# A change to a kernel

A Trainium2 kernel in raw Bass. Each change is traced through the code before it is run; then its result is given, and at the end why.

## The inputs

From the reference program:

~~~python
D_MODEL = 1024
BATCH = 1
SEQ = 512
DEPTH = 2
CHUNK = 64
N_MEM = 256
HEAD_DIM = 64
N_HEADS = D_MODEL // HEAD_DIM
DECAY_LORA = 64
AAA_LORA = 64
GATE_LORA = 128
GN_EPS = 64e-5
N_MIX = 6
SB_BLOCK = 128
X_HEADS = 4
X_HEAD_DIM = D_MODEL // X_HEADS
N_GROUPS = 4
EXPERTS_PER_GROUP = 8
TOP_K = 2
D_EXPERT = 256
NORM_EPS = 1e-6
N_RWKV = (DEPTH + 1) // 2
N_SB = DEPTH // 2
kernel_name = "rwkv7_stickbreak_memx_hmoe_trunk"
_drawn_inputs = setup_inputs
def setup_inputs(seed: int = 0) -> dict:
    key = jax.random.key(seed)
    ks = iter(jax.random.split(key, 48))
    f32 = jnp.float32
    C, H, N = D_MODEL, N_HEADS, HEAD_DIM
    G, E, F = N_GROUPS, EXPERTS_PER_GROUP, D_EXPERT
    def nrm(shape, scale):
        return jax.random.normal(next(ks), shape, f32) * scale
    def gain(shape):
        return 1.0 + nrm(shape, 0.02)
    return {
        "x": nrm((BATCH, SEQ, C), 1.0),
        "mem": nrm((BATCH, N_MEM, C), 1.0),
        "norm_mix": gain((DEPTH, C)),
        "norm_cross": gain((DEPTH, C)),
        "norm_ffn": gain((DEPTH, C)),
        "norm_mem": gain((C,)),
        "norm_final": gain((C,)),
        "rw_mix": jax.random.uniform(next(ks), (N_RWKV, N_MIX, C), f32),
        "rw_wr": nrm((N_RWKV, C, C), C ** -0.5),
        "rw_wk": nrm((N_RWKV, C, C), C ** -0.5),
        "rw_wv": nrm((N_RWKV, C, C), C ** -0.5),
        "rw_w0": jax.random.uniform(next(ks), (N_RWKV, C), f32, -2.5, 1.0),
        "rw_w1": nrm((N_RWKV, C, DECAY_LORA), C ** -0.5),
        "rw_w2": nrm((N_RWKV, DECAY_LORA, C), 0.5 * DECAY_LORA ** -0.5),
        "rw_a0": nrm((N_RWKV, C), 0.5),
        "rw_a1": nrm((N_RWKV, C, AAA_LORA), C ** -0.5),
        "rw_a2": nrm((N_RWKV, AAA_LORA, C), 0.5 * AAA_LORA ** -0.5),
        "rw_g1": nrm((N_RWKV, C, GATE_LORA), C ** -0.5),
        "rw_g2": nrm((N_RWKV, GATE_LORA, C), GATE_LORA ** -0.5),
        "rw_kk": 1.0 + nrm((N_RWKV, C), 0.1),
        "rw_ka": 1.0 + nrm((N_RWKV, C), 0.1),
        "rw_rk": nrm((N_RWKV, H, N), 0.1),
        "rw_lnx_w": gain((N_RWKV, C)),
        "rw_lnx_b": nrm((N_RWKV, C), 0.02),
        "rw_wo": nrm((N_RWKV, C, C), C ** -0.5),
        "sb_wqkv": nrm((N_SB, C, 3 * C), C ** -0.5),
        "sb_wo": nrm((N_SB, C, C), C ** -0.5),
        "xa_wq": nrm((DEPTH, C, C), C ** -0.5),
        "xa_wkv": nrm((C, 2 * C), C ** -0.5),
        "xa_wo": nrm((DEPTH, C, C), C ** -0.5),
        "moe_wg": nrm((DEPTH, C, G), C ** -0.5),
        "moe_bg": nrm((DEPTH, G), 0.01),
        "moe_we": nrm((DEPTH, C, G * E), C ** -0.5),
        "moe_be": nrm((DEPTH, G * E), 0.01),
        "moe_w1": nrm((DEPTH, G, E, C, F), C ** -0.5),
        "moe_w3": nrm((DEPTH, G, E, C, F), C ** -0.5),
        "moe_w2": nrm((DEPTH, G, E, F, C), F ** -0.5),
    }
def setup_inputs(seed=0):
    import zlib
    import numpy as np
    out = dict(_drawn_inputs(seed))
    spreads = {}
    factors = {'norm_cross': 5.488, 'norm_final': 7.486, 'moe_bg': 3.335, 'moe_be': 4.36}
    for name, (base, spread) in spreads.items():
        noise = np.random.default_rng([zlib.crc32(name.encode()), seed]).standard_normal(out[name].shape)
        drawn = base * np.exp(spread * noise) if base else spread * noise
        out[name] = __import__('jax').numpy.asarray(drawn.astype(out[name].dtype))
    for name, factor in factors.items():
        out[name] = (out[name] * factor).astype(out[name].dtype)
    return out
~~~

## The kernel

This version passes the check below. Parts that the changes do not touch are left out, as marked.

~~~python
from contextlib import ExitStack
import concourse.bass as bass
from concourse import mybir
F32 = mybir.dt.float32
I32 = mybir.dt.int32
ALU = mybir.AluOpType
ACT = mybir.ActivationFunctionType
AX = mybir.AxisListType
P = 128
C = 1024
T = 512
NT = T // P
KC = C // P
NPAIR = KC
HD = 64
CH = 64
NCH = T // CH
# ... lines 18 to 28 left out
DECAY_C = float(2.718281828459045 ** -0.5)
# ... lines 30 to 41 left out
FIRST, OWNER = {}, []
for _name, _n, _eng in PLAN:
    FIRST[_name] = len(OWNER)
    OWNER += [_eng[_g % len(_eng)] for _g in range(_n)]
NBANK = 4
def groups_done(g):
    return OWNER[:g + 1].count(OWNER[g])
UNITS = ["wr", "wr", "wk", "wk", "wv", "wv",
# ... lines 50 to 87 left out
def trunk(nc, A, out, scratch):
    ctx = ExitStack()
    with ctx:
# ... lines 91 to 93 left out
        def S(name):
            if name not in sems:
                sems[name] = ctx.enter_context(nc.semaphore(name))
            return sems[name]
        def gate(eng):
            eng.nop().then_inc(S("gates"), 1)
        PS = ctx.enter_context(nc.psum_tensor("PS", [P, 8, 512], F32))
# ... lines 101 to 117 left out
        def at(k1024, shape):
            n = 1
            for s in shape:
                n *= s
            o = int(k1024 * 1024)
            assert o + n <= ARENA, (o, n)
            return split(arena[:, o:o + n], shape)
        def split(v, shape):
            if len(shape) == 1:
                return v
            names = "abcd"[:len(shape)]
            return v.rearrange(f"p ({' '.join(names)}) -> p {' '.join(names)}",
                               **{names[j]: shape[j] for j in range(len(shape))})
        K_ = at(0, [KC, T])
        R_ = at(4, [KC, T])
        V_ = at(8, [KC, T])
# ... lines 134 to 137 left out
        KK = at(12, [KC, T])
        SG = at(16, [KC, T])
        AS = at(20, [KC, T])
        l1 = at(28, [KC, 256])
        w2s = at(30, [C])
# ... lines 143 to 149 stand in the diff
        one_ka = sb("one_ka", [P, KC])
        hones = sb("hones", [P, P])
        masks = sb("masks", [P, 5, P])
        U16s, U64s, U64i, L16s, Loff = [masks[:, n, :] for n in range(5)]
        ident2 = sb("ident2", [P, HD])
        PC = sb("PC", [P, NCH])
        gn_eps = sb("gn_eps", [P, 1])
        hW = h[:, :, :].rearrange("p t c -> p (t c)")
        S_ = hW[:, 0:512]
        Pe = hW[:, 512:1024]
        Pp = hW[:, 1024:1536]
        Pi = hW[:, 1536:2048]
# ... lines 162 to 169 stand in the diff
        K2 = at(27, [T])
        RK = at(27.5, [T])
        Bt = at(28, [NT, P])
# ... lines 173 to 175 left out
        GT = at(30, [NCH, P])
        Hs = at(31, [NCH, P])
        dPC = at(33.5, [NCH, HD])
# ... lines 179 to 181 left out
        def mat(slot, hh):
            o = (2 * slot + hh) * 512
            return split(ringW[:, o:o + 512], [NT, P])
# ... lines 185 to 224 left out
        def load_units(sp, u0, u1):
            for u in range(u0, u1):
                if u >= RING:
                    sp.wait_ge(S("proj_filled"), unit_last_group(u - RING) + 1)
# ... lines 229 to 233 left out
        def loads_first(sp):
            for t in range(NT):
                sp.dma_start(h[:, t, :], A["x"][0, P * t:P * t + P, :]).then_inc(S(f"x_in{t}"), 16)
            for n, g in enumerate([A["norm_mix"][0], A["norm_cross"][0], A["norm_ffn"][0], A["norm_mix"][1],
                                   A["norm_cross"][1], A["norm_ffn"][1], A["norm_mem"]]):
                sp.dma_start(gainT[:, n, :], g.rearrange("(p k) -> p k", k=KC)).then_inc(S("small_in"), 16)
            sp.dma_start(mixT[:, :, :], A["rw_mix"][0].rearrange("i (p k) -> p i k", k=KC)).then_inc(S("small_in"), 16)
            for n, g in enumerate([A["rw_w0"][0], A["rw_a0"][0], A["rw_kk"][0], A["rw_ka"][0]]):
                sp.dma_start(prow[8 * n:8 * n + 8, :], ldnat(g)).then_inc(S("small_in"), 16)
            sp.dma_start(prow[32:40, :], A["rw_rk"][0].rearrange("(j a) n -> j (a n)", a=2)).then_inc(S("small_in"), 16)
            for n, g in enumerate([A["rw_lnx_w"][0], A["rw_lnx_b"][0]]):
                sp.dma_start(prow[40 + 8 * n:48 + 8 * n, :], ldnat(g)).then_inc(S("small_in"), 16)
            sp.dma_start(l1[:, :, 0:64], src8(A["rw_w1"][0])).then_inc(S("small_in"), 16)
# ... lines 247 to 253 stand in the diff
            sp.wait_ge(S("filled"), NPAIR * NFILL)
            for t in range(NT):
                sp.dma_start(h[:, t, :], A["x"][0, P * t:P * t + P, :]).then_inc(S("x_again"), 16)
            for m in range(M // P):
                sp.dma_start(mem_rows[:, m, :], A["mem"][0, P * m:P * m + P, :]).then_inc(S("mem_in"), 16)
        def bcast(v):
# ... lines 260 to 265 stand in the diff
                pool.affine_select(out=v, in_=v, compare_op=op, fill=fill, base=base, pattern=pattern,
                                   channel_multiplier=cm).then_inc(S("const_step"), 1)
# ... lines 268 to 270 left out
            for m, v in ((ident, 0.0), (ident2, 0.0), (ones, 1.0), (hones, 1.0), (U16s, 1.0), (U64s, 1.0),
# ... lines 272 to 275 left out
            sel(ident2[:, :], ALU.not_equal, 1.0, 0, [[-1, HD]], 1)
            sel(ident2[:, :], ALU.not_equal, 1.0, -HD, [[-1, HD]], 1)
# ... lines 278 to 281 left out
            blocks(hones, HD)
            blocks(U16s, 16)
            sel(U16s[:, :], ALU.is_gt, 0.0, 0, [[1, P]], -1)
            blocks(U64s, CH)
            sel(U64s[:, :], ALU.is_gt, 0.0, 0, [[1, P]], -1)
            blocks(U64i, CH)
            sel(U64i[:, :], ALU.is_ge, 0.0, 0, [[1, P]], -1)
            blocks(L16s, 16)
            sel(L16s[:, :], ALU.is_gt, 0.0, 0, [[-1, P]], 1)
            blocks(Loff, CH)
            sel(Loff[:, :], ALU.is_gt, 0.0, 0, [[-1, P]], 1)
            pool.wait_ge(S("const_step"), n[0])
            pool.tensor_tensor(Loff[:, :], Loff[:, :], L16s[:, :], ALU.subtract).then_inc(S("const_ready"), 1)
        NORMS = [("mix0", NT), ("mem", M // P), ("cross0", NT), ("ffn0", NT), ("mix1", NT), ("cross1", NT),
                 ("ffn1", NT), ("final", NT)]
        NIDX = {n: j for j, (n, _) in enumerate(NORMS)}
        TILE0 = {n: sum(c for _, c in NORMS[:j]) for j, (n, _) in enumerate(NORMS)}
        TPOSE0 = {n: KC * j for j, (n, _) in enumerate(NORMS)}
        GAIN = {"mix0": 0, "cross0": 1, "ffn0": 2, "mix1": 3, "cross1": 4, "ffn1": 5, "mem": 6}
        def norm_act(act, name, src, tn, tile_ready):
# ... lines 302 to 307 left out
            act.activation(rms[:, 0:nt], rms[:, 0:nt], ACT.Sqrt).then_inc(S("norm_root"), 1)
        def norm_vec(vec, name, src, tn):
            nt = dict(NORMS)[name]
            vec.wait_ge(S("norm_squares"), TILE0[name] + nt)
            vec.tensor_scalar(rms[:, 0:nt], sumsq[:, 0:nt], 1.0 / C, EPS, ALU.mult, ALU.add)\
                .then_inc(S("norm_mean"), 1)
            vec.wait_ge(S("norm_root"), NIDX[name] + 1)
            vec.reciprocal(rstd[:, 0:nt], rms[:, 0:nt]).then_inc(S("norm_recip"), 1)
# ... lines 316 to 330 left out
        def xT_evac(eng, name, dst, which):
            nt = dict(NORMS)[name]
            for k in range(which, KC, 2):
# ... lines 334 to 336 left out
                if which == 0:
                    eng.activation(dst[:, k, 0:nt * P], PS[:, 6 + n % 2, 0:nt * P], ACT.Copy, scale=g)\
                        .then_inc(S("xT_act"), 1)
                else:
                    eng.tensor_scalar(dst[:, k, 0:nt * P], PS[:, 6 + n % 2, 0:nt * P], g, None, ALU.mult)\
# ... lines 342 to 345 left out
        def bank_free(pe, g):
            if g >= NBANK:
                pe.wait_ge(S("proj_out_" + OWNER[g - NBANK]), groups_done(g - NBANK))
        def group_out(eng, g):
            eng.wait_ge(S("proj_filled"), g + 1)
# ... lines 351 to 358 stand in the diff
                    unit_arrived(pe, u)
                bank_free(pe, g)
                for k in range(KC):
                    if j == 0:
                        ready(pe, k)
                    ins = pe.matmul(PS[:, g % NBANK, 0:n], ring[:, u % RING, k, P * (j % 4):P * (j % 4) + P],
                                    xt[:, k, 0:n], start=(k == 0), stop=(k == KC - 1))
                ins.then_inc(S("proj_filled"), 1)
        def project_tok(pe, g0, u0, xt, ready, tiles=NT):
            for half in range(2):
                unit_arrived(pe, u0 + half)
                for t in range(tiles):
                    g = g0 + tiles * half + t
                    bank_free(pe, g)
                    for k in range(KC):
                        if half == 0 and t == 0:
                            ready(pe, k)
# ... lines 376 to 383 stand in the diff
                for t in range(tiles):
                    act.activation(dst[:, t, 512 * half:512 * half + 512], group_out(act, g0 + tiles * half + t),
                                   ACT.Copy).then_inc(S("proj_out_A"), 1)
        def add_to_h(vec, g0, ready=None):
            for half in range(2):
                for t in range(NT):
                    if ready and half == 0:
                        ready(vec, t)
                    v = h[:, t, 512 * half:512 * half + 512]
                    vec.tensor_tensor(v, v, group_out(vec, g0 + NT * half + t), ALU.add)\
                        .then_inc(S("proj_out_V"), 1)
        MIXES = [("w1", 1), ("a1", 4), ("g1", 5), ("wr", 0), ("wk", 2), ("wv", 3)]
        LORA_AT = {"w1": (0, 64), "a1": (64, 64), "g1": (128, 128)}
        def rwkv_mix_vec(vec):
            vec.wait_ge(S("small_in"), SMALL)
            for k in range(KC):
                xT_there(vec, "mix0", k)
            vec.tensor_tensor(dx[:, :, 1:T], xT[:, :, 0:T - 1], xT[:, :, 1:T], ALU.subtract).then_inc(S("dx_ready"), 1)
            vec.tensor_scalar(dx[:, :, 0:1], xT[:, :, 0:1], -1.0, None, ALU.mult).then_inc(S("dx_ready"), 1)
            vec.wait_ge(S("dx_ready"), 2)
            for n, (name, i) in enumerate(MIXES):
                if n >= 2:
                    before = MIXES[n - 2][0]
                    vec.wait_ge(S("proj_filled"), FIRST[before] + dict((a, b) for a, b, _ in PLAN)[before])
                for k in range(KC):
                    vec.scalar_tensor_tensor(out=xm[n % 2][:, k, :], in0=dx[:, k, :], scalar=mixT[:, i, k:k + 1],
                                             in1=xT[:, k, :], op0=ALU.mult, op1=ALU.add).then_inc(S("mixed"), 1)
        def rwkv_proj_pe(pe):
            pe.wait_ge(S("small_in"), SMALL)
            pe.transpose(PS[:, 5, 0:7 * KC], prow[:, :], ident[0:7 * KC, 0:7 * KC]).then_inc(S("prm_turned"), 1)
            for n, (name, _) in enumerate(MIXES):
                def ready(e, k, n=n):
                    e.wait_ge(S("mixed"), KC * n + k + 1)
                x_ = xm[n % 2]
                g = FIRST[name]
                if name in LORA_AT:
                    o, m = LORA_AT[name]
# ... lines 421 to 463 stand in the diff
                    .then_inc(S("pre_sig"), 1)
                act.activation(AS[:, j, :], PS[:, 5 + 2 * (j % 2), :], ACT.Sigmoid, bias=prm[:, 1, j:j + 1])\
                    .then_inc(S("pre_sig"), 1)
# ... lines 467 to 507 stand in the diff
                if not first:
                    pool.wait_ge(S("filled"), (j - 1) * NFILL + TK_FILLED)
                pool.tensor_copy(VTp, V_[:, j, :]).then_inc(S("vt_ready"), 1)
                pool.wait_ge(S("pe_ready"), 2 * j + 2)
                pool.wait_ge(S("b_ready"), j + 1)
# ... lines 513 to 519 stand in the diff
        def parity(m, q, hh):
            return m.rearrange("p (t q) d -> p t q d", q=2)[half(hh), :, q, half(hh)]
        RHS4 = ringW[:, 20 * 512:22 * 512].rearrange("p (a t n) -> p a t n", a=2, t=NT)
        def next_prepared(eng, body):
# ... lines 524 to 549 stand in the diff
                    act.wait_ge(S("filled"), i * NFILL + n + 1)
                    ins = act.activation(dst, src, ACT.Copy)
                    if last:
                        ins.then_inc(S("evac_A"), 1)
                for n, (step, hh, e) in enumerate(FILLS):
# ... lines 555 to 557 left out
                    if step == "TA":
                        evac(step, hh, RHS4[:, :, :, 0:HD], bank(b, NT, 2, HD).rearrange("p t a d -> p a t d"))
                    elif step == "WV":
                        evac(step, hh, RHS[hh][:, :, HD:P],
                             bank(b, NT, 2, HD)[:, :, hh, :])
                    elif step == "Y":
                        evac(step, hh, K_[:, i, :], PS[:, b, :])
                    elif step == "H":
                        for a in range(2):
                            evac(step, hh, parity(Hs, hh, a), bank(b, NT, P)[half(a), :, 0:HD], last=(a == 1))
                    else:
                        dst = {"TB": Bt, "TK": Kt, "TV": Vp}.get(step)
                        if dst is None:
                            dst = {"Q2": Q2, "Q2T": Q2T, "Q4": Q4, "Q4T": Q4T, "Q8": Q8, "X": Xm, "X2T": X2T}[step][hh]
# ... lines 572 to 598 stand in the diff
                for hh in range(2):
                    r = half(hh)
# ... lines 601 to 606 stand in the diff
                                         op0=ALU.mult, op1=ALU.mult).then_inc(S("p2_ready"), 1)
            def late_factors(j):
                vec.wait_ge(S("pf_ready"), j + 1)
                vec.tensor_tensor(AR[:, 1, :], R_[:, j, :], Pf, ALU.mult).then_inc(S("r_ready"), 1)
                vec.wait_ge(S("pc_ready"), j + 1)
                vec.tensor_tensor(dPC, ident2[:, :].unsqueeze(1).to_broadcast([P, NCH, HD]),
                                  PC[:, :].unsqueeze(2).to_broadcast([P, NCH, HD]), ALU.mult).then_inc(S("dpc_ready"), 1)
# ... lines 614 to 620 stand in the diff
                    b = bank_of(n)
                    vec.wait_ge(S("filled"), i * NFILL + n + 1)
                    def add(dst, src, old):
                        vec.tensor_tensor(dst, src, old, ALU.add).then_inc(S("evac_V"), 1)
                    def masked(dst, src, m, nt):
                        return vec.tensor_tensor(dst, src, over(m, nt), ALU.mult)
                    if step == "BN":
                        vec.tensor_tensor(V_[:, i, :], V_[:, i, :], PS[:, b, :], ALU.mult).then_inc(S("evac_V"), 1)
                    elif step in ("A0", "A1", "B0", "B1"):
# ... lines 630 to 634 left out
                    elif step == "CC":
# ... lines 636 to 638 left out
                        vec.tensor_tensor(Z[hh], MdT[hh], over(ident, NT), ALU.add).then_inc(S("z_begun"), 1)
                    elif step in ("Z2", "Z3", "Z4"):
                        if step == "Z2":
                            vec.wait_ge(S("z_begun"), 2 * i + hh + 1)
                        add(Z[hh], bank(b, NT, P), Z[hh])
                    elif step == "XT":
                        vec.tensor_copy(XT[hh], bank(b, NT, P)).then_inc(S("evac_V"), 1)
                    elif step == "R1":
                        vec.tensor_copy(RHS[hh], bank(b, NT, P)).then_inc(S("evac_V"), 1)
                    elif step in ("R2", "R3"):
                        add(RHS[hh], bank(b, NT, P), RHS[hh])
                    elif step == "RP":
                        add(Rpp, PS[:, b, :], AR[:, 1, :])
                    elif step == "G":
                        for a in range(2):
                            ins = vec.tensor_tensor(parity(GT, hh, a), bank(b, NT, P)[half(a), :, 0:HD],
                                                    dPC.rearrange("p (t q) d -> p t q d", q=2)[half(a), :, hh, :],
                                                    ALU.add)
                        ins.then_inc(S("evac_V"), 1)
                    else:
# ... lines 659 to 675 stand in the diff
                def fill(step, hh):
                    n = FILL_NO[step, hh]
                    m = bank_before(n)
                    need = [FILL_NO[d] for d in NEEDS.get(step, lambda hh: [])(hh)] + ([m] if m is not None else [])
# ... lines 680 to 690 left out
                AT = split(AR[:, 0, :], [NT, P])
                products = {"Q2": (MdT, Md), "Q2T": (Md, MdT), "WV": (WT, [Vp, Vp]), "Q4": (Q2T, Q2),
                            "Q4T": (Q2, Q2T), "Z2": (Q2, Z), "Q8": (Q4T, Q4), "Z3": (Q4, Z), "Z4": (Q8, Z),
                            "X": (Z, Nf), "XT": (Nf, Z), "R1": (Z, RHS), "X2T": (Xm, XT), "R2": (X2T, RHS),
                            "R3": (XT, RHS), "CC": ([AT, AT], [split(m, [NT, P]) for m in BT])}
                def y_local(t):
                    o = slice(P * t, P * t + P)
                    for a in range(2):
                        pe.matmul(PS[half(a), yb, o], RHS[a][:, t, HD:P], RBT[a][:, t, :], start=(t == 0), stop=False,
# ... lines 700 to 703 left out
                for n, (step, hh, e) in enumerate(FILLS):
# ... lines 705 to 707 left out
                    if step in ("TA", "TB", "TK", "TV"):
                        src = {"TA": AR[:, 0, :], "TB": B2, "TK": K2, "TV": VTp}[step]
                        if step == "TA":
                            pe.wait_ge(S("p2_ready"), NP2 * i + NP2)
                        if step == "TV":
                            pe.wait_ge(S("vt_ready"), i + 1)
                        if step == "TB":
                            pe.wait_ge(S("b2_ready"), 2 * i + 2)
# ... lines 716 to 718 left out
                    elif step == "BN":
                        pe.matmul(PS[:, b, :], hones[:, :], RK, start=True, stop=True).then_inc(S("filled"), 1)
                    elif step in ("A0", "A1", "B0", "B1"):
                        if step == "A0":
                            pe.wait_ge(S("r_ready"), i + 1)
# ... lines 724 to 739 left out
                    elif step in ("G", "H"):
                        if step == "G":
                            pe.wait_ge(S("dpc_ready"), i + 1)
# ... lines 743 to 759 left out
                    elif step == "Y":
                        for c in range(1, NCH):
                            if c == 1:
                                pe.wait_ge(S("evac_V"), i * NEV["V"] + evacs(FILL_NO["RP", 0]))
                            if c == NCH - 1:
                                pe.wait_ge(S("evac_V"), i * NEV["V"] + evacs(FILL_NO[f"S{NCH - 2}", 0]))
# ... lines 766 to 771 left out
        def gn_pe(pe):
            pe.wait_ge(S("evac_A"), NPAIR * NEV["A"])
            pe.wait_ge(S("evac_V"), NPAIR * NEV["V"])
            for j in range(KC):
                if j >= 2:
                    pe.wait_ge(S("gn_centred"), j - 1)
                pe.matmul(PS[:, 4 + j % 2, :], hones[:, :], YT[:, j, :], start=True, stop=True).then_inc(S("gn_summed"), 1)
            for j in range(KC):
# ... lines 780 to 784 left out
                pe.matmul(PS[:, 4 + j % 2, :], hones[:, :], Ysq[:, j, :], start=True, stop=True).then_inc(S("gn_summed"), 1)
# ... lines 786 to 793 left out
        def gn_vec(vec):
            for j in range(KC):
                vec.wait_ge(S("gn_summed"), j + 1)
                vec.scalar_tensor_tensor(out=YT[:, j, :], in0=PS[:, 4 + j % 2, :], scalar=-1.0 / HD, in1=YT[:, j, :],
                                         op0=ALU.mult, op1=ALU.add).then_inc(S("gn_centred"), 1)
        def post_vec(vec):
            st = S("post_step")
            for j in range(KC):
                vec.wait_ge(S("gn_root"), j + 1)
                vec.reciprocal(Ysd[:, j, :], Ysd[:, j, :]).then_inc(S("gn_recip"), 1)
# ... lines 804 to 806 left out
            for j in range(KC):
                vec.wait_ge(st, j + 1)
                vec.tensor_scalar(YT[:, j, :], YT[:, j, :], prm[:, 5, j:j + 1], prm[:, 6, j:j + 1],
                                  ALU.mult, ALU.add).then_inc(st, 1)
            for j in range(KC):
                vec.wait_ge(st, KC + j + 1)
                vec.tensor_tensor(YT[:, j, :], YT[:, j, :], V_[:, j, :], ALU.add).then_inc(st, 1)
# ... lines 814 to 817 left out
        def post_pe(pe):
            for j in range(KC):
                bank_free(pe, GPRE + j)
                pe.matmul(PS[:, (GPRE + j) % NBANK, :], g2s[:, P * j:P * j + P], sg1[:, :], start=True, stop=True)\
                    .then_inc(S("proj_filled"), 1)
# ... lines 823 to 825 left out
        def mem_pe(pe):
            norm_pe(pe, "mem", mem_tn)
            def ready(e, k):
# ... lines 829 to 850 left out
        def cross_pe(pe, l):
# ... lines 852 to 867 left out
            for x in range(XH):
# ... lines 869 to 882 left out
                for v in range(2):
# ... lines 884 to 888 left out
                    ins.then_inc(S("proj_filled"), 1)
            project_tok(pe, FIRST[xo], UNITS.index(xo), oT, lambda e, k: group_evacuated(e, FIRST[xv] + k))
        def cross_act(act, l, before):
# ... lines 892 to 894 left out
            def out(x):
                for v in range(2):
                    act.activation(oT[:, 2 * x + v, :], group_out(act, FIRST[f"xv{l}"] + 2 * x + v), ACT.Copy)\
                        .then_inc(S("proj_out_A"), 1)
# ... lines 899 to 912 left out
        def cross_vec(vec, l):
# ... lines 914 to 926 left out
            for x in range(XH):
# ... lines 928 to 931 left out
                vec.reciprocal(xsum[:, x % 2, :], xsum[:, x % 2, :]).then_inc(S("x_recip"), 1)
# ... lines 933 to 936 left out
                for m in range(2):
                    vec.wait_ge(S("x_turned"), 2 * n + m + 1)
                    if x >= 2:
                        vec.wait_ge(S("proj_filled"), FIRST[f"xv{l}"] + 2 * (x - 1))
# ... lines 941 to 996 left out
        def sb_act(act):
# ... lines 998 to 1001 left out
            def out(j):
                act.wait_ge(S("sb_summed"), j + 2)
                act.activation(oTS[:, j, :], PS[:, 6, :], ACT.Copy).then_inc(S("sb_oT"), 1)
# ... lines 1005 to 1158 left out
        def moe_route_loads(sp, l):
            sp.wait_ge(S("proj_filled"), FIRST[f"xo{l}"] + 8)
# ... lines 1161 to 1185 left out
        def moe_route_act(act, l):
# ... lines 1187 to 1189 left out
            act.activation(sc[:, :, 0:G], mel2[:, :, 0:G], ACT.Exp).then_inc(S("route_exp"), 1)
            act.wait_ge(S("route_a"), 2 * l + 2)
            act.activation(ed, ed, ACT.Exp).then_inc(S("route_exp"), 1)
        def moe_route_vec(vec, l):
# ... lines 1194 to 1210 left out
            vec.tensor_tensor(mel2[:, :, 0:G], gl, wide(gmax, G), ALU.subtract).then_inc(S("route_a"), 1)
# ... lines 1212 to 1233 left out
            vec.tensor_tensor(OO, O1, O2, ALU.add).then_inc(S("chosen"), 1)
            vec.tensor_tensor(ed, v2, v1, ALU.subtract).then_inc(S("route_a"), 1)
# ... lines 1236 to 1309 left out
        def moe_first_loads(sp, l):
            sp.wait_ge(S("proj_filled"), FIRST["so" if l else "rwo"] + 8)
            load_pair(sp, l, 0, 0)
        def moe_loads(sp, l):
            sp.wait_ge(S("proj_filled"), FIRST[f"xo{l}"] + 8)
# ... lines 1315 to 1326 left out
        def moe_pool(pool, l):
            pool.wait_ge(S("table_ready"), l + 1)
            pool.wait_ge(S("rows_out"), 16 * NT * (l + 1))
            with pool.Fori(0, NPE // 2) as j:
                for p in range(2):
                    pool.wait_ge(S(f"xg_free{p}"), (NPE // 2 + 1) * l + j + 1)
                    pool.tensor_copy(xi[p][:, :], table[:, bass.ds(2 * j + p, 1)]).then_inc(S(f"xi_ready{p}"), 1)
# ... lines 1334 to 1429 left out
        def moe_act(act, l):
            def body(j, p, last):
# ... lines 1432 to 1439 left out
                act.activation(d, s, ACT.Copy).then_inc(S("ye_a"), 1)
# ... lines 1441 to 1475 left out
        def further_pool(pool, l):
            st = S(f"over_step{l}")
            def body(j, at_step):
                at_step(1)
                pool.tensor_copy(xi[0][:, :], table[:, bass.ds(NPE + j, 1)]).then_inc(st, 1)
# ... lines 1481 to 1518 left out
        def further_act(act, l):
            st = S(f"over_step{l}")
            def body(j, at_step):
# ... lines 1522 to 1527 left out
                act.activation(d, s, ACT.Copy).then_inc(st, 1)
# ... lines 1529 to 1563 left out
        def _(sp):
# ... lines 1565 to 1579 left out
            load_units(sp, at_unit("xo1"), len(UNITS))
# ... lines 1581 to 1597 left out
        def _(act):
            norm_act(act, "mix0", h, tn0, lambda e, t: e.wait_ge(S(f"x_in{t}"), 16))
# ... lines 1600 to 1606 stand in the diff
            for l in range(2):
                if l == 1:
# ... lines 1609 to 1614 left out
            final_act(act)
        @block.tensor
        def _(pe):
# ... lines 1618 to 1624 stand in the diff
            post_pe(pe)
            for l in range(2):
                if l == 1:
# ... lines 1628 to 1634 left out
        def _(vec):
# ... lines 1636 to 1638 left out
            vec.wait_ge(S("small_in"), SMALL)
# ... lines 1640 to 1683 left out
~~~

## The check

Each version is built for the chip and then run in the instruction-level simulator with its race detector on. The run must end, and the outputs must be finite and agree with the reference within bounds. A version can fail by a data race, a semaphore race, a deadlock, NaN or inf, wrong values, a read of memory that it has not written, or a refusal by the build. The simulator fills memory that was never written with NaN and refuses most reads of bytes that still belong to an earlier tile.

## Change 1, to the kernel above

~~~diff
--- before.py
+++ after.py
@@ -143,7 +143,7 @@
         a2s = at(31, [C])
         g2s = at(32, [C])
         sg1 = at(33, [T])
-        tw = at(33.5, [T])
+        twa = at(33.5, [T])
         mixT = sb("mixT", [P, 6, KC])
         prow = sb("prow", [7 * KC, P])
         prm = sb("prm", [P, 7, KC])
@@ -162,8 +162,7 @@
         Pf = hW[:, 2048:2560]
         bb = hW[:, 2560:3072]
         notfirst = hW[:, 3072:3584]
-        ta = hW[:, 3584:4096]
-        VTp = ta
+        VTp = hW[:, 3584:4096]
         k2 = at(24, [T])
         AR = at(24.5, [2, T])
         B2 = at(26.5, [T])
@@ -247,7 +246,7 @@
             sp.dma_start(l1[:, :, 64:128], src8(A["rw_a1"][0])).then_inc(S("small_in"), 16)
             sp.dma_start(l1[:, :, 128:256], src8(A["rw_g1"][0])).then_inc(S("small_in"), 16)
             sp.dma_start(w2s[0:HD, :], A["rw_w2"][0]).then_inc(S("small_in"), 16)
-            sp.dma_start(a2s[0:HD, :], A["rw_a2"][0]).then_inc(S("small_in"), 16)
+            sp.dma_start(a2s[HD:P, :], A["rw_a2"][0]).then_inc(S("small_in"), 16)
             sp.dma_start(g2s[:, :], A["rw_g2"][0]).then_inc(S("small_in"), 16)
         SMALL = 16 * (7 + 1 + 7 + 6)
         def loads_after_pairs(sp):
@@ -260,6 +259,8 @@
             return bass.AP(tensor=v.tensor, offset=v.offset, ap=[[0, P]] + [list(x) for x in v.ap])
         def constants(pool):
             n = [0]
+            pool.memset(w2s[HD:P, :], 0.0).then_inc(S("rates_padded"), 1)
+            pool.memset(a2s[0:HD, :], 0.0).then_inc(S("rates_padded"), 1)
             def sel(m, op, fill, base, pattern, cm, view=None):
                 pool.wait_ge(S("const_step"), n[0])
                 v = m if view is None else view
@@ -351,8 +352,8 @@
             return PS[:, g % NBANK, :]
         def group_evacuated(eng, g):
             eng.wait_ge(S("proj_out_" + OWNER[g]), groups_done(g))
-        def project_T(pe, g0, u0, xt, n, ready, chunks=8):
-            for j in range(chunks):
+        def project_T(pe, g0, u0, xt, n, ready, chunks=range(8)):
+            for j in chunks:
                 g = g0 + j
                 u = u0 + j // 4
                 if j % 4 == 0:
@@ -376,8 +377,8 @@
                         ins = pe.matmul(PS[:, g % NBANK, :], xt[:, k, P * t:P * t + P],
                                         ring[:, (u0 + half) % RING, k, :], start=(k == 0), stop=(k == KC - 1))
                     ins.then_inc(S("proj_filled"), 1)
-        def evac_T(act, g0, dst, n=T, chunks=8):
-            for j in range(chunks):
+        def evac_T(act, g0, dst, n=T, chunks=range(8)):
+            for j in chunks:
                 act.activation(dst[:, j, 0:n], group_out(act, g0 + j)[:, 0:n], ACT.Copy).then_inc(S("proj_out_A"), 1)
         def evac_tok(act, g0, dst, tiles=NT):
             for half in range(2):
@@ -421,43 +422,55 @@
                     bank_free(pe, g)
                     for k in range(KC):
                         ready(pe, k)
-                        ins = pe.matmul(PS[0:m, g % NBANK, :], l1[:, k, o:o + m], x_[:, k, :],
+                        ins = pe.matmul(PS[HD:P, g % NBANK, :] if name == "a1" else PS[0:m, g % NBANK, :],
+                                        l1[:, k, o:o + m], x_[:, k, :],
                                         start=(k == 0), stop=(k == KC - 1))
                     ins.then_inc(S("proj_filled"), 1)
+                elif name == "wv":
+                    rates_pe(pe)
+                    project_T(pe, g, UNITS.index(name), x_, T, ready, range(4))
+                    norms_pe(pe)
+                    project_T(pe, g, UNITS.index(name), x_, T, ready, range(4, 8))
                 else:
                     project_T(pe, g, UNITS.index(name), x_, T, ready)
         def rwkv_proj_act(act):
-            act.activation(tw[0:HD, :], group_out(act, FIRST["w1"])[0:HD, :], ACT.Tanh).then_inc(S("proj_out_A"), 1)
-            act.activation(ta[0:HD, :], group_out(act, FIRST["a1"])[0:HD, :], ACT.Copy).then_inc(S("proj_out_A"), 1)
+            act.activation(twa[0:HD, :], group_out(act, FIRST["w1"])[0:HD, :], ACT.Tanh).then_inc(S("proj_out_A"), 1)
+            act.activation(twa[HD:P, :], group_out(act, FIRST["a1"])[HD:P, :], ACT.Copy).then_inc(S("proj_out_A"), 1)
             act.activation(sg1[:, :], group_out(act, FIRST["g1"]), ACT.Sigmoid).then_inc(S("proj_out_A"), 1)
             evac_T(act, FIRST["wr"], R_)
             evac_T(act, FIRST["wk"], K_)
-            evac_T(act, FIRST["wv"], V_)
+            rates_act(act)
+            evac_T(act, FIRST["wv"], V_, chunks=range(4))
+            exponentials(act, 0, True)
+            evac_T(act, FIRST["wv"], V_, chunks=range(4, 8))
         def prm_vec(vec):
             vec.wait_ge(S("prm_turned"), 1)
             vec.tensor_copy(prm[:, :, :], PS[:, 5, 0:7 * KC].rearrange("p (n j) -> p n j", n=7)).then_inc(S("prm_ready"), 1)
             vec.wait_ge(S("prm_ready"), 1)
             vec.tensor_scalar(one_ka[:, :], prm[:, 3, :], -1.0, 1.0, ALU.mult, ALU.add).then_inc(S("prm_ready"), 1)
-        def rwkv_pre_pe(pe):
+        def rates_pe(pe):
             group_evacuated(pe, FIRST["a1"])
+            pe.wait_ge(S("rates_padded"), 2)
             for j in range(KC):
                 if j >= 2:
                     pe.wait_ge(S("pre_sig"), 2 * j - 2)
                 else:
                     xT_there(pe, "mix0", 6 + j)
                     pe.wait_ge(S("prm_ready"), 1)
-                pe.matmul(PS[:, 4 + 2 * (j % 2), :], w2s[0:HD, P * j:P * j + P], tw[0:HD, :], start=True, stop=True)
-                pe.matmul(PS[:, 5 + 2 * (j % 2), :], a2s[0:HD, P * j:P * j + P], ta[0:HD, :], start=True, stop=True)\
+                pe.matmul(PS[:, 4 + 2 * (j % 2), :], w2s[:, P * j:P * j + P], twa, start=True, stop=True)
+                pe.matmul(PS[:, 5 + 2 * (j % 2), :], a2s[:, P * j:P * j + P], twa, start=True, stop=True)\
                     .then_inc(S("pre_filled"), 1)
-            pe.wait_ge(S("const_ready"), 1)
+        def norms_pe(pe):
+            pe.wait_ge(S("pre_sig"), 2 * KC)
             for j in range(KC):
                 pe.wait_ge(S("pre_sq"), j + 1)
-                group_evacuated(pe, FIRST["wv"] + 7)
                 if j >= 4:
                     pe.wait_ge(S("pre_norm"), j - 3)
-                pe.matmul(PS[:, j % 4, :], hones[:, :], KK[:, j, :], start=True, stop=True).then_inc(S("pre_summed"), 1)
-        def rwkv_pre_act(act):
+                pe.matmul(PS[:, 4 + j % 4, :], hones[:, :], KK[:, j, :], start=True, stop=True)\
+                    .then_inc(S("pre_summed"), 1)
+        def rates_act(act):
             act.wait_ge(S("prm_ready"), 2)
+            act.wait_ge(S("mixed"), KC * len(MIXES))
             for j in range(KC):
                 act.wait_ge(S("pre_filled"), j + 1)
                 act.activation(SG[:, j, :], PS[:, 4 + 2 * (j % 2), :], ACT.Sigmoid, bias=prm[:, 0, j:j + 1])\
@@ -467,41 +480,35 @@
             for j in range(KC):
                 group_evacuated(act, FIRST["wk"] + j)
                 act.activation(KK[:, j, :], K_[:, j, :], ACT.Square, scale=prm[:, 2, j:j + 1]).then_inc(S("pre_sq"), 1)
-            act.wait_ge(S("pre_norm"), KC)
-            act.activation(KK[:, :, :], KK[:, :, :], ACT.Sqrt).then_inc(S("pre_root"), 1)
         def rwkv_pre_vec(vec):
-            for j in range(KC):
-                vec.wait_ge(S("pre_summed"), j + 1)
-                vec.tensor_scalar(KK[:, j, :], PS[:, j % 4, :], 1e-24, None, ALU.max).then_inc(S("pre_norm"), 1)
-            vec.wait_ge(S("pre_root"), 1)
-            vec.reciprocal(KK[:, :, :], KK[:, :, :]).then_inc(S("pre_recip"), 1)
-            vec.wait_ge(S("pre_recip"), 1)
-            for j in range(KC):
-                vec.scalar_tensor_tensor(out=KK[:, j, :], in0=K_[:, j, :], scalar=prm[:, 2, j:j + 1],
-                                         in1=KK[:, j, :], op0=ALU.mult, op1=ALU.mult).then_inc(S("kk_ready"), 1)
             vec.memset(notfirst, 1.0).then_inc(S("notfirst_ready"), 1)
             vec.wait_ge(S("notfirst_ready"), 1)
             vec.memset(split(notfirst, [NCH, CH])[:, :, 0:1], 0.0).then_inc(S("notfirst_ready"), 1)
             vec.wait_ge(S("notfirst_ready"), 2)
+            vec.wait_ge(S("pre_sig"), 2 * KC)
+            sums(vec, 0, True)
+            for j in range(KC):
+                vec.wait_ge(S("pre_summed"), j + 1)
+                vec.tensor_scalar(KK[:, j, :], PS[:, 4 + j % 4, :], 1e-24, None, ALU.max).then_inc(S("pre_norm"), 1)
+            normalise(vec, 0)
         NP2 = 6
         TK_FILLED = FILL_NO["TK", 1] + 1
         def half(hh):
             return slice(HD * hh, HD * hh + HD)
         def pair_pool(pool):
+            pool.wait_ge(S("pre_filled"), KC)
+            pool.memset(GT, 0.0).then_inc(S("zeros_ready"), 1)
+            pool.memset(Hs, 0.0).then_inc(S("zeros_ready"), 1)
             pool.wait_ge(S("proj_filled"), FIRST["wv"] + 8)
-            pool.wait_ge(S("pre_filled"), KC)
             for hh in range(2):
-                if hh:
-                    pool.wait_ge(S("zeros_ready"), 2)
+                pool.wait_ge(S("zeros_ready"), 2 + 2 * hh)
                 pool.memset(BT[hh][half(1 - hh), :], 0.0).then_inc(S("zeros_ready"), 1)
                 pool.memset(KT[hh][half(1 - hh), :], 0.0).then_inc(S("zeros_ready"), 1)
-            pool.wait_ge(S("zeros_ready"), 4)
-            pool.memset(GT, 0.0).then_inc(S("zeros_ready"), 1)
-            pool.memset(Hs, 0.0).then_inc(S("zeros_ready"), 1)
             def prepare(j, first=False):
                 if not first:
                     pool.wait_ge(S("p2_ready"), NP2 * j)
                     pool.wait_ge(S("b2_ready"), 2 * j)
+                pool.wait_ge(S("kk_ready"), j + 1)
                 pool.tensor_tensor(bb, KK[:, j, :], AS[:, j, :], ALU.mult).then_inc(S("b_ready"), 1)
                 pool.wait_ge(S("k2_step"), j + 1)
                 pool.tensor_tensor(k2, k2, K_[:, j, :], ALU.mult).then_inc(S("k2_ready"), 1)
@@ -513,7 +520,7 @@
                 pool.tensor_tensor(B2, bb, Pe, ALU.mult).then_inc(S("b2_ready"), 1)
                 pool.wait_ge(S("k2_ready"), j + 1)
                 pool.tensor_tensor(K2, k2, Pe, ALU.mult).then_inc(S("b2_ready"), 1)
-            pool.wait_ge(S("kk_ready"), KC)
+            pool.wait_ge(S("zeros_ready"), NZERO)
             prepare(0, True)
             with pool.Fori(1, NPAIR) as j:
                 prepare(j)
@@ -524,26 +531,33 @@
             with eng.Fori(0, NPAIR - 1) as i:
                 body(i, i + 1)
             body(NPAIR - 1, None)
+        def exponentials(act, j, first=False):
+            act.wait_ge(S("pre_norm"), KC)
+            act.activation(KK[:, j, :], KK[:, j, :], ACT.Sqrt).then_inc(S("kk_root"), 1)
+            if not first:
+                act.wait_ge(S("p2_ready"), NP2 * j)
+                act.wait_ge(S("b2_ready"), 2 * j)
+                act.wait_ge(S("r_ready"), j)
+            act.wait_ge(S("sum_ready"), 3 * j + 1)
+            act.activation(Pf, S_, ACT.Exp, scale=-DECAY_C).then_inc(S("pf_ready"), 1)
+            act.activation(Pi, S_, ACT.Exp, scale=DECAY_C).then_inc(S("pi_ready"), 1)
+            if not first:
+                act.wait_ge(S("dpc_ready"), j)
+            act.activation(PC[:, :], split(S_, [NCH, CH])[:, :, CH - 1], ACT.Exp, scale=-DECAY_C)\
+                .then_inc(S("pc_ready"), 1)
+            act.wait_ge(S("sum_ready"), 3 * j + 2)
+            act.activation(Pp, Pp, ACT.Exp, scale=-DECAY_C).then_inc(S("pe_ready"), 1)
+            act.wait_ge(S("sum_ready"), 3 * j + 3)
+            act.activation(Pe, Pe, ACT.Exp, scale=DECAY_C).then_inc(S("pe_ready"), 1)
         def pair_act(act):
-            def prepare(j, first=False):
-                if not first:
-                    act.wait_ge(S("p2_ready"), NP2 * j)
-                    act.wait_ge(S("b2_ready"), 2 * j)
+            def prepare(j):
+                act.wait_ge(S("p2_ready"), NP2 * j)
+                act.wait_ge(S("b2_ready"), 2 * j)
+                k2_step(j)
+                exponentials(act, j)
+            def k2_step(j):
                 act.activation(k2, AS[:, j, :], ACT.Identity, bias=one_ka[:, bass.ds(j, 1)],
                                scale=prm[:, 3, bass.ds(j, 1)]).then_inc(S("k2_step"), 1)
-                if not first:
-                    act.wait_ge(S("r_ready"), j)
-                act.wait_ge(S("sum_ready"), 3 * j + 1)
-                act.activation(Pf, S_, ACT.Exp, scale=-DECAY_C).then_inc(S("pf_ready"), 1)
-                act.activation(Pi, S_, ACT.Exp, scale=DECAY_C).then_inc(S("pi_ready"), 1)
-                if not first:
-                    act.wait_ge(S("dpc_ready"), j)
-                act.activation(PC[:, :], split(S_, [NCH, CH])[:, :, CH - 1], ACT.Exp, scale=-DECAY_C)\
-                    .then_inc(S("pc_ready"), 1)
-                act.wait_ge(S("sum_ready"), 3 * j + 2)
-                act.activation(Pp, Pp, ACT.Exp, scale=-DECAY_C).then_inc(S("pe_ready"), 1)
-                act.wait_ge(S("sum_ready"), 3 * j + 3)
-                act.activation(Pe, Pe, ACT.Exp, scale=DECAY_C).then_inc(S("pe_ready"), 1)
             def body(i, following):
                 def evac(step, hh, dst, src, last=True):
                     n = FILL_NO[step, hh]
@@ -572,27 +586,33 @@
                         evac(step, hh, dst, bank(b, NT, P))
                     if step == "TK" and following is not None:
                         prepare(following)
-            act.wait_ge(S("kk_ready"), KC)
+            act.wait_ge(S("proj_filled"), FIRST["wv"] + 8)
+            k2_step(0)
             act.wait_ge(S("zeros_ready"), NZERO)
-            prepare(0, True)
             next_prepared(act, body)
         NZERO = 6
+        def sums(vec, j, first=False):
+            if not first:
+                vec.wait_ge(S("pc_ready"), j)
+                vec.wait_ge(S("pe_ready"), 2 * j)
+                vec.wait_ge(S("b2_ready"), 2 * j)
+                vec.wait_ge(S("p2_ready"), NP2 * j)
+            vec.tensor_tensor_scan(S_, notfirst, SG[:, j, :], 0.0, ALU.mult, ALU.add).then_inc(S("sum_ready"), 1)
+            vec.wait_ge(S("sum_ready"), 3 * j + 1)
+            vec.tensor_tensor(Pp, S_, SG[:, j, :], ALU.subtract).then_inc(S("sum_ready"), 1)
+            s3 = split(S_, [NCH, CH])
+            vec.tensor_tensor(split(Pe, [NCH, CH]), s3, s3[:, :, CH - 1:CH].to_broadcast([P, NCH, CH]),
+                              ALU.subtract).then_inc(S("sum_ready"), 1)
+        def normalise(vec, j):
+            vec.wait_ge(S("kk_root"), j + 1)
+            vec.reciprocal(KK[:, j, :], KK[:, j, :]).then_inc(S("kk_recip"), 1)
+            vec.wait_ge(S("kk_recip"), j + 1)
+            vec.scalar_tensor_tensor(out=KK[:, j, :], in0=K_[:, j, :], scalar=prm[:, 2, bass.ds(j, 1)],
+                                     in1=KK[:, j, :], op0=ALU.mult, op1=ALU.mult).then_inc(S("kk_ready"), 1)
         def pair_vec(vec):
             mask = {"A": (U16s, U64i), "B": (U64s, U64i), "C": (L16s, Loff)}
             def over(m, n):
                 return m[:, :].unsqueeze(1).to_broadcast([P, n, P])
-            def sums(j, first=False):
-                if not first:
-                    vec.wait_ge(S("pc_ready"), j)
-                    vec.wait_ge(S("pe_ready"), 2 * j)
-                    vec.wait_ge(S("b2_ready"), 2 * j)
-                    vec.wait_ge(S("p2_ready"), NP2 * j)
-                vec.tensor_tensor_scan(S_, notfirst, SG[:, j, :], 0.0, ALU.mult, ALU.add).then_inc(S("sum_ready"), 1)
-                vec.wait_ge(S("sum_ready"), 3 * j + 1)
-                vec.tensor_tensor(Pp, S_, SG[:, j, :], ALU.subtract).then_inc(S("sum_ready"), 1)
-                s3 = split(S_, [NCH, CH])
-                vec.tensor_tensor(split(Pe, [NCH, CH]), s3, s3[:, :, CH - 1:CH].to_broadcast([P, NCH, CH]),
-                                  ALU.subtract).then_inc(S("sum_ready"), 1)
             def factors(j):
                 vec.wait_ge(S("k2_ready"), j + 1)
                 vec.wait_ge(S("pi_ready"), j + 1)
@@ -601,6 +621,7 @@
                     vec.tensor_tensor(KT[hh][r, :], k2[r, :], Pi[r, :], ALU.mult).then_inc(S("p2_ready"), 1)
                     vec.tensor_tensor(BT[hh][r, :], bb[r, :], Pi[r, :], ALU.mult).then_inc(S("p2_ready"), 1)
                 vec.wait_ge(S("pe_ready"), 2 * j + 1)
+                vec.wait_ge(S("kk_ready"), j + 1)
                 vec.scalar_tensor_tensor(out=AR[:, 0, :], in0=KK[:, j, :], scalar=-1.0, in1=Pp,
                                          op0=ALU.mult, op1=ALU.mult).then_inc(S("p2_ready"), 1)
                 vec.scalar_tensor_tensor(out=RK, in0=R_[:, j, :], scalar=prm[:, 4, bass.ds(j, 1)], in1=k2,
@@ -614,7 +635,7 @@
             def body(i, following):
                 own = i * NEV["V"]
                 if following is not None:
-                    sums(following)
+                    sums(vec, following)
                 for n, (step, hh, e) in enumerate(FILLS):
                     if e != "V":
                         continue
@@ -659,17 +680,19 @@
                         c = int(step[1:])
                         vec.wait_ge(S("evac_A"), i * NEV["A"] + evacs(FILL_NO["H", 1]))
                         add(Hs[:, c, :], PS[:, b, 0:P], Hs[:, c, :])
+                    if (step, hh) == ("BN", 0) and following is not None:
+                        normalise(vec, following)
                     if (step, hh) == ("B1", 1) and following is not None:
                         factors(following)
                 if following is not None:
                     late_factors(following)
-            vec.wait_ge(S("zeros_ready"), NZERO)
-            sums(0, True)
             factors(0)
             late_factors(0)
+            vec.wait_ge(S("zeros_ready"), NZERO)
             next_prepared(vec, body)
         def pair_pe(pe):
-            pe.wait_ge(S("kk_ready"), KC)
+            group_evacuated(pe, FIRST["wv"] + 7)
+            pe.wait_ge(S("pre_norm"), KC)
             pe.wait_ge(S("zeros_ready"), NZERO)
             pe.nop().then_inc(S("banks_clear"), 1)
             with pe.Fori(0, NPAIR) as i:
@@ -1600,7 +1623,6 @@
             act.wait_ge(S("small_in"), SMALL)
             xT_evac(act, "mix0", xT, 0)
             rwkv_proj_act(act)
-            rwkv_pre_act(act)
             pair_act(act)
             gn_act(act)
             mem_act(act)
@@ -1618,7 +1640,6 @@
             pe.wait_ge(S("const_ready"), 1)
             norm_pe(pe, "mix0", tn0)
             rwkv_proj_pe(pe)
-            rwkv_pre_pe(pe)
             pair_pe(pe)
             gn_pe(pe)
             mem_pe(pe)
~~~

### Trace

1. Hunks in order.
- `tw` becomes `twa` (arena 33.5K); `ta` goes; `VTp` keeps hW 3584:4096.
- `a2s` loads into partitions 64:128; Pool zeroes `w2s[64:128]` and `a2s[0:64]` (`rates_padded`).
- `project_T`/`evac_T` take ranges.
- a1 output moves to PSUM partitions 64:128; wv splits around `rates_pe`, `norms_pe`.
- ACT: `rates_act`, wv 0..3, `exponentials(0)`, wv 4..7.
- Rates matmuls use K=128; norms move to banks 4..7.
- Sqrt and reciprocal become per pair (`kk_root`, `kk_recip`, `kk_ready`).
- `rwkv_pre_vec`: `notfirst` and `sums(0)` first, then the max loop.
- `pair_pool`: GT/Hs zeroed earlier; `zeros_ready` waits 2, 4, 6.
- Prologues of `pair_act`, `pair_vec`, `pair_pe` change.

2. Padding. w1 writes PSUM 0:64 into `twa[0:64]`, a1 writes PSUM 64:128 into `twa[64:128]`. The output starts at 64, a start the Trainium skill's "TensorE: Matmul & The Clock Gate" page lists for tile positions. `group_evacuated(FIRST["a1"])` counts the w1 and a1 evacuations, so all of `twa` is written. `w2s` upper half and `a2s` lower half are zero after `rates_padded >= 2`; DMA halves are disjoint from memset halves and covered by `small_in`. Zero times finite gives the old products.

3. Who else occupies SG, AS, KK? SG is 16K..20K, AS 20K..24K, KK 12K..16K. The definitions of `xT`, `dx`, `xm` are left out. `rates_act` waits `mixed >= 48`, so every VectorE access to `xT`, `dx`, `xm` has finished. The PE still reads `xm[1]` for wv afterwards; its place is not printed. `k2` (24K) is written by `k2_step(0)` only after `proj_filled >= FIRST["wv"]+8`, and BT/KT memsets keep the same wait, consistent with live projection operands at 24K and in the ring.

4. Deadlock walk through the wv phase. VectorE issues mix 5 after `proj_filled` covers wr, which the PE finishes before wk. The PE runs `rates_pe`: j=0,1 fill banks 4/5, 6/7; j=2 waits `pre_sig >= 2`, j=7 `>= 12`. ACT reaches `rates_act` after wk evacuations, needs `prm_ready >= 2` and `mixed >= 48`; both arrive without the PE's later work, provided `prm_vec` is called before or just after the mixing (call order left out). wv 0..3 need `bank_free` of wk 4..7: done. `norms_pe` waits `pre_sig >= 16`, `pre_sq >= j+1`, and for j=4..7 `pre_norm >= 1..4`. VectorE: `sums(0)` needs only `pre_sig >= 16`, then the max loop gives `pre_norm` 1..8. ACT evacuates wv 0..3, then `exponentials(0)` waits `pre_norm >= 8`, met. The PE's wv 4..7 need evacuations of wv 0..3, already issued. No cycle.

5. Banks 4..7. Norm j writes bank 4+j%4 after all 16 sigmoids have read them; j=4 reuses bank 4 after `pre_norm >= 1`. `pair_pe` waits `pre_norm >= 8` and the last wv evacuation before touching any bank. The dropped `const_ready` wait for `hones` is covered by the wait at the head of the PE block. KK[j]: Square, then matmul (`pre_sq`), max (`pre_summed`), Sqrt (`pre_norm >= 8`), reciprocal (`kk_root`), product (`kk_recip`). Chain closed.

6. hW overlays `h`. `notfirst`, S_, Pp, Pe are written by VectorE after mixing, which waits on `xT_there`, downstream of the norm's reads of `h`. ACT's Pf/Pi/Pp/Pe writes wait `sum_ready` 1, 2, 3. The scan reads SG[0] after `pre_sig >= 16`.

7. GT/Hs. GT is 30K..31K (`w2s`), Hs 31K..32K (`a2s`). `pre_filled >= 8` is attached to each a2s matmul, and the PE page states matmuls complete in program order, so all readers are done. `zeros_ready`: 2 after GT/Hs, hh=0 waits 2, brings 4; hh=1 waits 4, brings 6 = NZERO. Each wait equals the full count issued so far, all from Pool.

8. Does `factors(0)` need the dropped `zeros_ready` wait? It writes KT/BT, AR (24.5K) and RK (27.5K). It waits `k2_ready >= 1`, produced in Pool's `prepare(0)`, which follows `zeros_ready >= 6` and `proj_filled >= wv+8`. Ordered. It reads `bb`: `b_ready` is not in the printed waits of `factors`, and that hunk leaves the neighbouring lines as they were; Pool issues `bb` before `k2`, on the same partitions, as before. `R_` is evacuated before `rates_act`. `dPC` (33.5K) overwrites `twa` after `pc_ready >= 1`, downstream of `pre_sig >= 16` and so of the rates matmuls.

9. Who orders Pool's `tensor_copy(VTp, V_[:, j, :])` for j=0 after ACT's write of `V_[:, 0]`? The old `kk_ready >= KC` is gone. Now `kk_ready >= 1` follows `kk_root`, the Sqrt issued on ACT after that evacuation. A closer chain: Pool waits `proj_filled >= wv+8`; group wv+4 ran `bank_free`, waiting on the evacuation of wv+0. Closed. That chain covers V_[0..3]. For j=4..7 `prepare` waits `filled >= (j-1)*NFILL + TK_FILLED`, and the PE starts fills after `group_evacuated(wv+7)`. VectorE's "BN" write of V_[i] also follows `filled`.

10. K_[j] is overwritten by the "Y" evacuation of pair j. `normalise(j)` now reads K_[j] in body j-1, before `factors(j)`, whose `p2_ready` gates pair j's fills. Safe. Square read K_ after `group_evacuated`; VectorE inherits that through `pre_summed`.

11. Loop ordering, pair 1. ACT `prepare(1)` after "TK": waits `p2_ready >= 6`, `b2_ready >= 2`, `k2_step`, Sqrt KK[1] (`kk_root` 2), `r_ready >= 1`, `sum_ready >= 4`. VectorE body(0): `sums(1)` first, needing `pc_ready 1`, `pe_ready 2`, `b2_ready 2`, `p2_ready 6`, all from the prologue. After BN, `normalise(1)` waits `kk_root >= 2`. Can ACT's TK evacuation depend on a VectorE evacuation after BN? FILLS is left out; the passing code has `factors(following)` after B1 waiting on the same ACT `prepare`, and TK needs only `b2_ready` from Pool, while the A fills follow BN. If BN precedes TK in FILLS, the TK fill needs only evacuations up to BN's or ACT's, which are issued. If `prepare` runs after both ("TK",0) and ("TK",1), that would double the counts, but `TK_FILLED = FILL_NO["TK", 1]` and the passing code fix this; hh there labels a single entry. Last trip: `following=None`, no normalise; total `kk_ready` 8, Pool j=7 waits 8, produced in body 6.

12. Does the `k2` write in `prepare(j)` keep its guards? `p2_ready >= 6j` and `b2_ready >= 2j` cover RK/KT reads and K2. `k2_step(0)` has `prm_ready >= 2` earlier on ACT. Pool's `bb` waits `kk_ready >= j+1`; AS is covered via `kk_ready`, downstream of VectorE's `pre_sig >= 16`. Each new semaphore has one incrementing engine, one increment per pair, waited on in lockstep.

13. Loop-index operands: `KK[:, j, :]` and `K_[:, j, :]` with register j, and `bass.ds(j, 1)` for `prm`, match forms already used in these loops. Sqrt alternates with Exp; the "ScalarE: Activation LUTs" page states the back end places table loads, a time cost only.

14. Forecast. No printed line leads to a fault. The riskiest new accesses are SG/AS/KK written while wv still reads `xm[1]` (layout unseen; `mixed >= 48` does not cover the PE's wv reads) and Pool's read of `V_[:, 0]`, closed by `proj_filled >= FIRST["wv"] + 8` through `bank_free`. A race from an unseen overlay remains the main residual risk; a pass is expected.

Verdict before the run: it passes the check (chance of passing: 66 in 100).

### Result

The version failed with a data race.

~~~text
RaceCondition: Serialization hazard (Pool instruction with Q7 core 0 writing SBUF partitions 64-79 then Pool instruction with Q7 core 4 writing SBUF partitions 64-79): the earlier instruction is Pool instruction #5 and engine Pool is only synchronized with Pool instructions through #4 when the current instruction issues; two Q7 cores both reading, or both writing, the same 16 SBUF partitions at the same time can corrupt data and hang the Pool engine (seen on trn2 hardware). Make the Pool engine wait for the earlier instruction's completion before it issues the current one.
Earlier instruction:
I-456 :  PL Memset out=[dt.float32@arena_set+2258944:[[34816, 64], [1, 1024]]] mode=Const constant=0  update:S[rates_padded]++1
Current instruction:
I-458 :  PL Memset out=[dt.float32@gn_eps_set:[[1, 128], [1, 1]]] mode=Const constant=975685036  update:S[const_step]++1
~~~

## Trying a fix

The message pairs two Pool memsets. The earlier, I-456, raises `rates_padded`: it is `pool.memset(w2s[HD:P, :], 0.0)`, on partitions 64 to 127. Q7 cores are counted from the start partition, so core 0 takes 64-79. The current one, I-458, fills `gn_eps` on all 128 partitions, where core 4 takes 64-79. The new line that set it off is the `w2s` memset; no wait stands between, and Pool is synchronized only through #4, while the memset is #5. The `a2s[0:HD, :]` memset starts at 0, so its cores keep their usual partitions. One repair is to make Pool wait for the `w2s` memset before any full-width instruction. One wait right after the two memsets covers every later one. In `pair_pool` the half-tile memsets already have such waits: `zeros_ready` at 2, 4 and 6.

~~~diff
--- before.py
+++ after.py
@@ -262,4 +262,5 @@
             pool.memset(w2s[HD:P, :], 0.0).then_inc(S("rates_padded"), 1)
             pool.memset(a2s[0:HD, :], 0.0).then_inc(S("rates_padded"), 1)
+            pool.wait_ge(S("rates_padded"), 2)
             def sel(m, op, fill, base, pattern, cm, view=None):
                 pool.wait_ge(S("const_step"), n[0])
~~~

Both increments of `rates_padded` come from the two memsets just issued, so the wait for 2 ends only after both have completed and cannot deadlock. The `gn_eps` memset then issues behind #5. No count, address or later wait changes, and the PE's own wait for 2 stays valid. The remaining risk is a second fault hidden behind this early one, in the reordered wv phase or an overlay that is not printed; the traced chains there appear closed. Chance of passing: 80 in 100.

The patched version passed the check.

The run confirms that one wait for both memsets lets the whole change pass; the patched version was not run on a chip. The patch cures the fault, since Pool now waits for real completion. It gives up the overlap of the two memsets with the constants that follow. Waiting for 2 also holds Pool for the `a2s` memset, whose cores stay on their usual partitions. The `gn_eps` memset itself stands in left-out lines and is known here only from the message. The printed code shows no other place to mend.

## Why change 1 failed

The deciding rule comes from the message: two Q7 cores must not both read, or both write, the same 16 partitions at once, whatever the tensors. Before the change, the tiles that the printed lines of `constants` write cover all partitions, so each core kept to its own 16.

The Trainium skill's "GPSIMD Engine Reference" confirms that consecutive Pool instructions are no barrier between cores. On a chip, whether the two cores meet depends on timing, and this version was not run on one.

The trace in hindsight. Step 2 went wrong. It closed the padding with "DMA halves are disjoint from memset halves and covered by `small_in`", testing the memsets against the DMAs and the PE's `rates_padded` wait. It never looked at the Pool instructions issued next, as if Pool instructions on different tensors needed no ordering.

The printed code pointed there: the memsets stood before any wait printed in `constants`, `w2s[HD:P, :]` starts at partition 64, and the old `pair_pool` already put `pool.wait_ge(S("zeros_ready"), 4)` between its half-partition memsets of `BT` and `KT` and the full-partition `pool.memset(GT, 0.0)`, a write that shares no bytes with them.

Step 7's counts 2, 4, 6 recount correctly but were read only as semaphore totals. Step 11's "passing code fix this" about TK rested on unprinted FILLS, though it did no harm. Step 12's "Each new semaphore has one incrementing engine, one increment per pair" is false for `rates_padded`, which is new and gets two increments in all, before any pair. Step 14's "No printed line leads to a fault" was false, and the "unseen overlay" that it named as the main residual risk was not the fault: the two writes go to different tensors. The trace named no second fault, and the patched version passed with none showing.

To carry over. When a change adds a Pool compute instruction with an operand that starts at a partition other than 0, such as 64, look for other Pool compute instructions in which a different Q7 core reads, or writes, the same 16 partitions as this one does, even of a different tensor. Check that Pool waits for the earlier one to complete before it issues the later one. Where both operands start at the same partition, as in the memsets of `BT` and `KT` for one `hh`, the same core serves the same partitions, and this rule asks for no wait between them.
